# A change to a kernel

A Trainium2 kernel in raw Bass. Each change is traced through the code before it is run; then its result is given, and at the end why.

## The inputs

From the reference program:

~~~python
D_MODEL = 1024
BATCH = 1
SEQ = 256
DEPTH = 2
GRID_W = 64
CTX_LEN = 256
N_MIXERS = 2
N_HEADS = 16
HEAD_DIM = D_MODEL // N_HEADS
NA_KH = 8
NA_KW = 16
NA_QCB = NA_KW
NA_KCB = 2 * NA_KW
WA_KV_HEADS = 4
WA_GROUPS = N_HEADS // WA_KV_HEADS
WA_WINDOW = 128
WA_BLOCK = 128
D_FF = 2816
FFN_RES = 0.5
ROPE_BASE = 10000.0
N_MOD = 9
ALPHA = (2 * DEPTH) ** 0.25
BETA = (8 * DEPTH) ** -0.25
LN_EPS = 1e-5
NEG_INF = -1e30
N_NA_LAYERS = (DEPTH + 1) // 2
N_WA_LAYERS = DEPTH // 2
EPS = 1e-6
FFN_DIM = 1408
Q_BLOCK = 128
SB_HEADS = 4
SB_HEAD_DIM = 64
SB_WIDTH = SB_HEADS * SB_HEAD_DIM
ML_HEADS = 4
ML_HEAD_DIM = 128
ML_WIDTH = ML_HEADS * ML_HEAD_DIM
ML_CHUNK = 128
ML_CONV = 4
ML_FORGET_BIAS_LO = 3.0
ML_FORGET_BIAS_HI = 6.0
MLA_HEADS = 4
MLA_NOPE = 64
MLA_ROPE = 32
MLA_QK = MLA_NOPE + MLA_ROPE
MLA_V = 64
MLA_WIDTH = MLA_HEADS * MLA_V
MLA_Q_RANK = 256
MLA_KV_RANK = 128
ROPE_THETA = 10000.0
N_BRANCH = 3
N_IN = sum(w for _, w in SEGMENTS)
_drawn_inputs = setup_inputs
def setup_inputs(seed=0):
    out = dict(first_inputs(seed))
    for name, value in second_inputs(seed + 1).items():
        if name != "x":
            out[name + "_2"] = value
    return out
def setup_inputs(seed=0):
    import zlib
    import numpy as np
    out = dict(_drawn_inputs(seed))
    spreads = {}
    factors = {'b_mod': 4.81,
     'na_rpb': 8.0,
     'wa_sinks': 8.0,
     'ffn1_norm_2': 4.368,
     'mix_norm_2': 3.165,
     'ml_conv_b_2': 50.69,
     'ml_out_norm_2': 7.252,
     'mla_q_norm_2': 8.0,
     'mla_kv_norm_2': 8.0,
     'mla_q_gain_2': 8.0,
     'mla_k_gain_2': 8.0,
     'ffn2_norm_2': 5.486}
    for name, (base, spread) in spreads.items():
        noise = np.random.default_rng([zlib.crc32(name.encode()), seed]).standard_normal(out[name].shape)
        drawn = base * np.exp(spread * noise) if base else spread * noise
        out[name] = __import__('jax').numpy.asarray(drawn.astype(out[name].dtype))
    for name, factor in factors.items():
        out[name] = (out[name] * factor).astype(out[name].dtype)
    return out
~~~

## The kernel

This version passes the check below. Parts that the changes do not touch are left out, as marked.

~~~python
from contextlib import ExitStack
import numpy as np
import concourse.bass as bass
from concourse import mybir
P = 128
D = 1024
KC = D // P
S = 256
T2 = 2 * S
FF = 2816
HALF = FF // 2
FC = HALF // P
# ... lines 13 to 35 left out
class Tally:
# ... lines 37 to 45 left out
    def at(self, *label):
        label = label[0] if len(label) == 1 else label
        if (self.name, label) not in self.book:
            self.book.setdefault("missing", set()).add((self.name, label))
        return self.sem, self.book.get((self.name, label), 1)
def columns(*widths):
    at, out = 0, {}
# ... lines 53 to 73 left out
        at, n = cols[name]
# ... lines 75 to 152 left out
    for ph in phases.values():
        ph.u0 = u
        u += ph.n
    return phases
def build(nc, A, book):
# ... lines 158 to 169 left out
    banks = ctx.enter_context(nc.psum_tensor("banks", [P, 8, 512], F32))
# ... lines 171 to 262 left out
        at, n = cols[name]
        return table[:, at:at + n]
    def vec2(l, name, k=0, n=1):
        at = VEC2[name][0] + k
# ... lines 267 to 290 left out
    PE_, ACT_, DVE_, POOL_ = tally("pe_step"), tally("act_step"), tally("dve_step"), tally("pool_step")
# ... lines 292 to 311 left out
    def split_lo(dve, u, it=None, early=False):
        if u >= n_units or (it is None and u in split_early and not early):
            return
        n = unit_size[u]
        dve.wait_ge(hi_done, plus(u + 1, 2, it))
        dve.tensor_tensor(wlo[u % 2][:, 0:n], raw[u % 2][:, 0:n], whi[u % 2][:, 0:n].bitcast(F32),
                          ALU.subtract).then_inc(lo_done, 1)
# ... lines 319 to 331 left out
    def split_lo_piece(dve, u, piece):
# ... lines 333 to 340 left out
        else:
            ins.then_inc(*DVE_.up(("first half lo", u)))
    def split_lo_half(dve, u, piece):
# ... lines 344 to 348 left out
        else:
            ins.then_inc(*DVE_.up(("first half lo", u)))
    def sweep(e, ph, one, tail=0):
# ... lines 352 to 418 left out
    def first_latents_pe(pe, u, s):
        pe.wait_ge(*DVE_.at("first half lo", u))
# ... lines 421 to 432 left out
        u0, u1 = ph.u0, ph.u0 + 1
# ... lines 434 to 507 left out
    def start_loads(sp):
        def chunk(n):
# ... lines 510 to 520 left out
        chunk(0)
        load(sp, phases["L0.ffn0.in0"], 0, 0, None)
        residual(0)
        chunk(1)
        chunk(2)
        residual(1)
        chunk(3)
        load(sp, phases["L0.ffn0.in0"], 1, 1, None)
        chunk(4)
        residual(2)
        chunk(5)
        residual(3)
        chunk(6)
        chunk(7)
# ... lines 535 to 547 left out
    def start_units_pe(pe):
        def chunk(u, k):
# ... lines 550 to 561 left out
        for k in range(KC + SECOND_BEHIND):
            if k + SCALES_AHEAD < KC:
                scale_column_pe(pe, k + SCALES_AHEAD)
            if k < KC:
                pe.wait_ge(*DVE_.at("u", 0, k))
                chunk(0, k)
            if k == SECOND_BEHIND:
                start_unit(pe, 1)
            if k >= SECOND_BEHIND:
                chunk(1, k - SECOND_BEHIND)
    def start_vectors_dve(dve, n):
        at = VEC1["b_mod"][0] + n
# ... lines 574 to 578 left out
    def start_dve(dve):
# ... lines 580 to 584 left out
        for n in range(KC):
# ... lines 586 to 590 left out
            if n == 0:
                split_lo(dve, 0)
# ... lines 593 to 595 left out
            if n == 4:
                split_lo(dve, 1, early=True)
# ... lines 598 to 609 left out
        at = VEC1["b_mod"][0]
# ... lines 611 to 819 left out
    def norm_in_parts_dve(dve, s, gated_by, ready):
        u0 = out_of(s).u0
        split_lo(dve, u0 + 3)
# ... lines 823 to 868 left out
        split_lo(dve, u0 + 5, early=True)
# ... lines 870 to 884 left out
    def last_context_dve(dve, i, next_unit):
# ... lines 886 to 905 left out
        if i == 2:
# ... lines 907 to 910 left out
            split_lo(dve, next_unit)
# ... lines 912 to 932 left out
        u0 = out_of(s).u0
# ... lines 934 to 970 left out
        before = None if cc <= 4 else part
# ... lines 972 to 1061 left out
        u0 = phases[f"M{l}.z"].u0
# ... lines 1063 to 1092 left out
        at = VEC2[name][0]
# ... lines 1094 to 1127 left out
    def norm2_dve(dve, s, l, name, x_hi, x_lo):
        u = TAKES[s].u0 + 2
        dve.wait_ge(*ACT_.at("rstd", s))
        for cc in range(KC + 1):
            if cc == 3:
                first_z_dve(dve, l, 0)
                split_lo(dve, u)
# ... lines 1135 to 1160 left out
    seen, at = {}, 0
    for name, ph in phases.items():
# ... lines 1163 to 1165 left out
    WIDE = dict(hi=fhi, lo=flo, a=silu_a, full=hidden)
    NARROW = dict(hi=f2hi, lo=f2lo, a=silu_a2, full=hidden2)
    folded_seen, at = {}, 0
# ... lines 1169 to 1172 left out
        ph = phases[name]
# ... lines 1174 to 1184 left out
    def folded_in_dve(dve, name, s, buf):
        ph = phases[name]
        def one(u, i, it):
            f, g = seen[name] + u - ph.u0, folded_seen[name] + u - ph.u0
            if u == ph.u0:
                if s == 7:
                    split_lo(dve, u + 2)
# ... lines 1192 to 1198 left out
            if u == ph.u0 and s != 7:
                split_lo(dve, u + 2)
# ... lines 1201 to 1204 left out
            if it is not None or ph.u0 < u < ph.u0 + ph.n - 1:
                split_lo(dve, u + 2, it)
            dve.wait_ge(f_hi, plus(f + 1, 2, it))
            dve.tensor_tensor(buf["lo"][:, i, 0:S], buf["full"][:, u % 2, 0:S],
# ... lines 1209 to 1211 left out
        ph = phases[name]
# ... lines 1213 to 1227 left out
        ph = phases[name]
# ... lines 1229 to 1241 left out
    def ffn_in_dve(dve, name, T, buf):
        ph = phases[name]
        def one(u, i, it):
            f = seen[name] + u - ph.u0
            if (T == T2 or u == ph.u0) and (u > ph.u0 or name != "L0.ffn0.in1"):
                split_lo(dve, u + 1, it)
# ... lines 1248 to 1253 left out
            if T == S and (it is not None or u + 1 < ph.u0 + ph.n):
                split_lo(dve, u + 2, it)
            dve.wait_ge(f_hi, plus(f + 1, 2, it))
            dve.tensor_tensor(buf["lo"][:, i, 0:T], buf["full"][:, u % 2, 0:T],
# ... lines 1258 to 1263 left out
    def ffn_out_pe(pe, name, T, buf, s=None):
        ph, before = phases[name], seen[name.replace("out", "in")]
        for i in range(ph.n if s is None else 2):
            start_unit(pe, ph.u0 + i)
            for half in range(2):
                feature_major(pe, ph.u0 + i, half, range(FC), buf["hi"], buf["lo"], T,
                              arrived=(lambda k: (f_split, before + k + 1)) if i + half == 0 else None)\
                    .then_inc(product, 1)
        if s is not None:
            out_in_parts_pe(pe, ph, FC, buf["hi"], buf["lo"], s)
    def out_pe(pe, name, T, x_hi, x_lo, arrived, s=None):
        ph = phases[name]
# ... lines 1276 to 1289 left out
        ph = phases[name]
# ... lines 1291 to 1321 left out
            squares_act(act, s, T, last_evicted(ph), (KC - 1,))
    def out_dve(dve, name, T, gated_by, ready, s=None):
        ph = phases[name]
        for i in range(2 if s in (1, 2, 3, 4) else ph.n):
            u = ph.u0 + i
            if i or name not in ("M0.wo", "M1.wo"):
                split_lo(dve, u + 1)
            if (s in FOLDED or s in FIRST_FOLDED) and i:
                for cc in (2 * i - 2, 2 * i - 1):
                    folded_lo_dve(dve, s, cc) if s in FOLDED else first_lo_dve(dve, s, cc)
            for half in range(2):
                cc = 2 * i + half
                dve.wait_ge(product, 2 * u + half + 1)
                if ready is not None:
                    dve.wait_ge(*ready(cc))
                for kind, a, b in kinds(T):
                    ins = dve.scalar_tensor_tensor(h[:, cc, a:b], banks[:, bank(u, half), a:b], gated_by(cc, kind),
                                                   h[:, cc, a:b], ALU.mult, ALU.add)
                if half == 0 and i == ph.n - 1:
                    ins.then_inc(*DVE_.up(("half of last unit", ph.u0)))
            ins.then_inc(evicted, 1)
            if name in MOD_FIRST:
                for n in range(MODS_PER_UNIT[name]):
                    if name == "L0.ffn0.out0" and i == ph.n - 1 and n == 1:
                        split_lo(dve, u + 2)
                    mod_products(dve, MOD_FIRST[name] + MODS_PER_UNIT[name] * i + n)
            if name == "M0.ffn0.out0" and i == 0:
                rope_angles_dve(dve)
                rope_reduce_dve(dve, 0)
            if name == "M0.ffn0.out0" and i == 1:
                rope_reduce_dve(dve, 1)
        if s in (1, 2, 3, 4):
            norm_in_parts_dve(dve, s, gated_by, ready)
        if s in FOLDED or s in FIRST_FOLDED:
            for cc in (KC - 2, KC - 1):
                folded_lo_dve(dve, s, cc) if s in FOLDED else first_lo_dve(dve, s, cc)
            if s in FIRST_FOLDED:
                split_lo_piece(dve, TAKES[s].u0 + 1, 0)
                split_lo_piece(dve, TAKES[s].u0 + 1, 1)
            else:
                split_lo(dve, TAKES[s].u0 + 1, early=True)
    def gate1(s):
        return lambda cc, kind: vG[:, s, cc, kind:kind + 1]
    def block1_ffn(engine, e, tag, s, T):
        after = dict(s=s + 1, T=T)
        if engine == "pe":
            for half in range(2):
                ffn_in_pe(e, f"{tag}.in{half}", s, T, uhi, ulo)
                ffn_out_pe(e, f"{tag}.out{half}", T, WIDE, s + 1 if half and T == T2 else None)
            if T == S:
                means_pe(e, s + 1, T, last_evicted(phases[f"{tag}.out1"]))
        if engine == "act":
            for half in range(2):
                ffn_in_act(e, f"{tag}.in{half}", T, WIDE)
                if half and T == T2:
                    norm_in_parts_act(e, s + 1)
                else:
                    out_act(e, f"{tag}.out{half}", **(after if half else {}))
        if engine == "dve":
            for half in range(2):
                ffn_in_dve(e, f"{tag}.in{half}", T, WIDE)
                out_dve(e, f"{tag}.out{half}", T, gate1(s),
                        last_evicted(phases[f"{tag}.out0"]) if half else lambda cc: POOL_.at("h", s, cc),
                        s + 1 if half and T == T2 else None)
        if engine == "pool":
            for part in ("in0", "out0", "in1"):
                if f"{tag}.{part}" in MOD_FIRST:
                    mod_loads(e, f"{tag}.{part}")
            if T == T2:
                if s == 3:
                    window_load(e)
                norm_in_parts_pool(e, s + 1)
            else:
                sums_pool(e, s + 1, T, last_evicted(phases[f"{tag}.out1"]), True)
    def window_load(pool):
        pool.wait_ge(mod_done, 2 * (MOD_CHUNKS - KC))
        pool.dma_start(window_tables, A["const_wa"]).then_inc(window_loaded, 16)
    def score_bank(n, side):
        return 4 * ((n + 1) % 2) + side
    def scores_pe(pe, tag, steps, n):
# ... lines 1402 to 1407 stand in the diff
                    mm = pe.matmul(banks[:, score_bank(n, side), 0:steps[n]["n"]], t[q], t[k],
                                   start=(i == 0), stop=(i == 2))
                    if i == 2:
                        mm.then_inc(*PE_.up((tag, "scores", n)))
            return
        for side, t in enumerate(steps[n]["tiles"]):
            pe.matmul(banks[:, score_bank(n, side), 0:steps[n]["n"]], t["q"], t["k"], start=True, stop=True)\
                .then_inc(*PE_.up((tag, "scores", n)))
    def attention_pe(pe, tag, steps):
        def transposes(n):
            w = steps[n]["n"]
            if n >= 1:
                pe.wait_ge(*ACT_.at(tag, "probs_t", n - 1))
            for side in range(2):
                pe.wait_ge(*DVE_.at(tag, "probs", n, side))
                for j in range(w // P):
                    mm = pe.transpose(banks[:, 2 + side, j * P:(j + 1) * P], probs(n, side)[:, j * P:(j + 1) * P],
                                      ident)
                mm.then_inc(*PE_.up((tag, "transposed", n, side)))
        def values(n):
            t = steps[n]
            pe.wait_ge(*ACT_.at(tag, "probs_t", n))
            if t["first"] and t["group"] >= 2:
                pe.wait_ge(*DVE_.at(tag, "out", t["group"] - 2))
            last = t["n"] // P - 1
            for j in range(last + 1):
                for side, tile in enumerate(t["tiles"]):
                    p0, a = tile["at"]
                    mm = pe.matmul(banks[p0:p0 + HD, 6 + t["group"] % 2, a:a + P], tile["v"][j],
                                   probs_t(n, side, t["most"])[:, j * P:(j + 1) * P],
                                   start=(j == 0), stop=(j == last))
            mm.then_inc(*PE_.up((tag, "values", n)))
        N = len(steps)
        for n in range(N + 1):
            if n + 2 < N:
                scores_pe(pe, tag, steps, n + 2)
            if n < N:
                transposes(n)
            if n >= 1:
                values(n - 1)
    def exps_act(act, tag, steps, n):
        w = steps[n]["n"]
        for side, t in enumerate(steps[n]["tiles"]):
            i = 2 * (n % 2) + side
            act.wait_ge(*DVE_.at(tag, "max", n, 1 if t["added"] is None else side))
            if n >= 2:
                act.wait_ge(*PE_.at(tag, "transposed", n - 2, side))
            act.activation(probs(n, side)[:, 0:w], banks[:, score_bank(n, side), 0:w], ACT.Exp, scale=-1.0,
                           bias=small[:, i:i + 1], accum_out=small[:, 4 + i:5 + i])\
                .then_inc(*ACT_.up((tag, "exp", n)))
            if t["sink"] is not None:
                act.activation(small[:, 8 + i:9 + i], t["sink"], ACT.Exp, bias=small[:, i:i + 1])\
                    .then_inc(*ACT_.up((tag, "sink", n, side)))
    def attention_act(act, tag, steps, y_hi, begun):
        N = len(steps)
        for n in range(N + 2):
            if begun <= n < N:
                exps_act(act, tag, steps, n)
            if 1 <= n <= N:
                m = n - 1
                w = steps[m]["n"]
                if m >= 2:
                    act.wait_ge(*PE_.at(tag, "values", m - 2))
                for side in range(2):
                    act.wait_ge(*PE_.at(tag, "transposed", m, side))
                    act.copy(probs_t(m, side, steps[m]["most"])[:, 0:w], banks[:, 2 + side, 0:w])\
                        .then_inc(*ACT_.up((tag, "probs_t", m)))
            if n >= 2 and steps[n - 2]["last"]:
                t = steps[n - 2]
                act.wait_ge(*PE_.at(tag, "values", n - 2))
                w = t["width"]
                act.copy(y_hi[:, t["chunk"], 0:w], banks[:, 6 + t["group"] % 2, 0:w])\
                    .then_inc(*ACT_.up((tag, "out", t["group"])))
    def attention_max_dve(dve, tag, steps, n):
        i, b, w = 2 * (n % 2), score_bank(n, 0), steps[n]["n"]
        lowest, of_rest = small[:, i:i + 2], small[:, 120 + i:122 + i]
        tiles = steps[n]["tiles"]
        if tiles[0]["added"] is None:
            dve.tensor_reduce(lowest, banks[:, b:b + 2, 0:w], AX.X, ALU.min).then_inc(*DVE_.up((tag, "max", n, 1)))
            return
        if tag == "L0":
            dve.tensor_reduce(of_rest, banks[:, b:b + 2, S:w], AX.X, ALU.min).then_inc(*DVE_.up())
            dve.wait_ge(*DVE_.here())
        for side, t in enumerate(tiles):
            if t["added ready"] is not None:
                dve.wait_ge(*t["added ready"])
            if tag == "L0":
                part, floor = banks[:, b + side, 0:S], of_rest[:, side:side + 1]
            else:
                part, floor = banks[:, b + side, :].rearrange("p (a b) -> p a b", a=2), t["sink below"]
            dve.tensor_tensor_reduce(part, part, t["added"], 1.0, floor, ALU.add, ALU.min,
                                     lowest[:, side:side + 1]).then_inc(*DVE_.up((tag, "max", n, side)))
    def attention_dve(dve, tag, steps, y_hi, y_lo):
        N = len(steps)
        for n in range(N + 3):
# ... lines 1503 to 1508 stand in the diff
                total, inv = small[:, 4 + i:6 + i], small[:, 12 + i:14 + i]
                dve.wait_ge(*ACT_.at(tag, "exp", m))
                if steps[m]["tiles"][1]["sink"] is not None:
                    dve.wait_ge(*ACT_.at(tag, "sink", m, 1))
                    dve.tensor_tensor(total, total, small[:, 8 + i:10 + i], ALU.add).then_inc(*DVE_.up())
                    dve.wait_ge(*DVE_.here())
                dve.reciprocal(inv, total).then_inc(*DVE_.up())
                dve.wait_ge(*DVE_.here())
                for side, t in enumerate(steps[m]["tiles"]):
                    pr = probs(m, side)[:, 0:t["n"]]
                    dve.tensor_scalar(pr, pr, inv[:, side:side + 1], None, ALU.mult)\
                        .then_inc(*DVE_.up((tag, "probs", m, side)))
            if n >= 3 and steps[n - 3]["last"]:
                t = steps[n - 3]
                dve.wait_ge(*ACT_.at(tag, "out", t["group"]))
                w = t["width"]
                dve.tensor_tensor(y_lo[:, t["chunk"], 0:w], banks[:, 6 + t["group"] % 2, 0:w],
                                  y_hi[:, t["chunk"], 0:w].bitcast(F32), ALU.subtract)\
                    .then_inc(*DVE_.up((tag, "out", t["group"])))
    def step(tiles, **more):
        n = tiles[0]["n"]
        return dict(tiles=tiles, n=n, **more)
    def na_steps():
        steps = []
        for ck in range(KC):
            for t in range(4):
                k0 = 0 if t < 2 else S
                tiles = []
                for side in range(2):
                    hd, p0 = 2 * ck + side, HD * side
                    tiles.append(dict(
                        q=qT[p0:p0 + HD, ck, t * P:(t + 1) * P], k=kT[p0:p0 + HD, ck, k0:T2], n=T2 - k0,
                        added=na_bias[ck % 2][:, side, t * S:(t + 1) * S] if t < 2 else None, sink=None,
                        v=[vv[:, kt, hd * HD:(hd + 1) * HD] for kt in range(k0 // P, 4)], at=(p0, t * P)))
                    tiles[-1]["added ready"] = POOL_.at("bias", hd, t) if t < 2 else None
                steps.append(step(tiles, group=ck, chunk=ck, first=(t == 0), last=(t == 3), width=T2, most=T2))
        return steps
    def wa_steps():
        steps = []
        for ck in range(KC):
            for t in range(2):
                tiles = []
                for side in range(2):
                    hd = 8 * (ck // 4) + ck % 4 + 4 * side
                    kv, p0 = 2 * (ck // 4) + side, HD * side
                    rows, qs, ks = slice(p0, p0 + HD), slice(t * P, t * P + P), ck // 4
                    tiles.append(dict(
                        **{"q hi": split_hi_of(ck)[rows, qs], "q lo": split_lo_of(ck)[rows, qs],
                           "k hi": split_hi_of(KC + ks)[rows, :], "k lo": split_lo_of(KC + ks)[rows, :]}, n=T2,
                        added=(window_mask[:, P:5 * P].rearrange("p (a b) -> p a b", a=2) if t == 0 else
                               window_mask[:, 0:6 * P].rearrange("p (a b) -> p a b", a=2)[:, :, 0:S]),
                        sink=sinks[:, hd:hd + 1], **{"sink below": sinks_below[:, hd:hd + 1]},
                        v=[vv[:, kt, kv * HD:(kv + 1) * HD] for kt in range(4)], at=(p0, t * P)))
                    tiles[-1]["added ready"] = (mask_loaded, 16)
                steps.append(step(tiles, group=ck, chunk=ck, first=(t == 0), last=(t == 1), width=S, most=T2))
        return steps
    def qkv_pe(pe, tag, s, Tq):
        for what, T in (("q", Tq), ("k", T2)):
            ph = phases[f"{tag}.{what}"]
            first = 0
            if what == "q" and Tq == T2:
                first_two_units_pe(pe, ph, s)
                first = 2
            elif what == "q":
                first_latents_pe(pe, ph.u0, s)
                first = 1
            elif Tq == S:
                for k in range(KC):
                    pe.wait_ge(*DVE_.at("u", s, k, 1))
            for i in range(first, ph.n):
                start_unit(pe, ph.u0 + i)
                for half in range(2):
                    feature_major(pe, ph.u0 + i, half, range(KC), uhi, ulo, T).then_inc(product, 1)
                if tag == "L1" and what == "q" and i < 3:
                    wa_rope_pe(pe, (2 * i - 2, 2 * i - 1))
                if tag == "L1" and what == "k":
                    wa_rope_pe(pe, range(4, KC))
        ph = phases[f"{tag}.v"]
        for i in range(ph.n):
            u = ph.u0 + i
            start_unit(pe, u)
            for tile in range(4):
                if i == ph.n - 1:
                    before_v_tile_pe(pe, tag, tile)
                out = banks[:, bank(u, tile // 2), (tile % 2) * 256:(tile % 2) * 256 + 256]
                mm = token_major(pe, u, out, tile, 0, 256, uhi, ulo)
                if tile % 2:
                    mm.then_inc(product, 1)
        before_v_tile_pe(pe, tag, 4)
    def before_v_tile_pe(pe, tag, tile):
        if tag == "L0":
            if tile == 0:
                scores_pe(pe, tag, na_steps(), 0)
            if tile == 2:
                pe.wait_ge(evicted, phases["L0.v"].u0 + 3)
                scores_pe(pe, tag, na_steps(), 1)
            return
# ... lines 1606 to 1612 stand in the diff
            scores_pe(pe, tag, wa_steps(), 1)
    def qkv_act(act, tag, Tq):
        for what, T, dst, scale in (("q", Tq, qT, -HD ** -0.5), ("k", T2, kT, 1.0)):
            ph = phases[f"{tag}.{what}"]
            ahead = tag == "L1" and what == "q"
            for i in range(ph.n):
                u = ph.u0 + i
                if i == 0 or not ahead:
                    split_hi(act, u + 1)
                if ahead and i < ph.n - 1:
                    split_hi(act, u + 2)
                if ahead and i == 2:
                    context_norm_act(act, 4, range(4, KC))
                for half in range(2):
                    act.wait_ge(product, 2 * u + half + 1)
                    ins = act.activation(dst[:, 2 * i + half, 0:T], banks[:, bank(u, half), 0:T], ACT.Copy, scale=scale)
                ins.then_inc(evicted, 1)
                if tag == "L1" and what == "k":
                    rotated_hi_act(act, range(4))
                if ahead and i < 2:
                    context_norm_act(act, 4, range(2 * i, 2 * i + 2))
        ph = phases[f"{tag}.v"]
        for i in range(ph.n):
# ... lines 1636 to 1642 stand in the diff
                if tag == "L1" and half:
                    act.wait_ge(mod_done, 2 * (MOD_CHUNKS - KC))
                    exps_act(act, tag, wa_steps(), 0)
                act.wait_ge(product, 2 * u + half + 1)
# ... lines 1647 to 1653 stand in the diff
        for what in "qkv":
# ... lines 1655 to 1661 stand in the diff
                if name == "L0.q" and i >= 2:
                    for n in range(2):
                        mod_products(dve, MOD_FIRST[name] + 2 * (i - 2) + n)
                if name in MODS_PER_UNIT:
                    for n in range(MODS_PER_UNIT[name]):
                        mod_products(dve, MOD_FIRST[name] + MODS_PER_UNIT[name] * i + n)
                if name == "L1.q":
# ... lines 1669 to 1674 stand in the diff
        ph = phases[f"{tag}.v"]
        e.wait_ge(evicted, ph.u0 + ph.n)
    def split_hi_of(j):
        return q_parts[:, j, S:T2] if j < KC else k_parts[:, j - KC + 2, 0:T2]
    def split_lo_of(j):
        return q_parts[:, j, 0:S] if j < KC else k_parts[:, j - KC, 0:T2]
    def rotated_full(j):
        return qT[:, j, 0:S] if j < KC else kT[:, j - KC, 0:T2]
    def rotated_hi_act(act, chunks):
        for j in chunks:
            act.wait_ge(*DVE_.at("rotated", j))
            act.copy(split_hi_of(j), rotated_full(j)).then_inc(*ACT_.up(("rotated hi", j)))
    def rotated_lo_dve(dve, chunks):
        for j in chunks:
            dve.wait_ge(*ACT_.at("rotated hi", j))
            dve.tensor_tensor(split_lo_of(j), rotated_full(j), split_hi_of(j).bitcast(F32), ALU.subtract)\
                .then_inc(*DVE_.up(("rotated lo", j)))
    def rope_chunk(j):
        return qT[:, j, 0:S] if j < KC else kT[:, j - KC, 0:S]
    def wa_rope_pe(pe, chunks):
        for j in chunks:
            pe.wait_ge(evicted, phases["L1.q"].u0 + j // 2 + 1)
            if j >= 4:
                pe.wait_ge(*DVE_.at("rotated", j - 4))
            if j == 2:
                pe.wait_ge(*DVE_.at("centred", 4, KC - 1, 1))
            pe.matmul(banks[:, 4 + j % 4, 0:S], c("rope_perm"), rope_chunk(j), start=True, stop=True)\
                .then_inc(*PE_.up(("swapped", j)))
    def wa_rope_dve(dve, units_done):
        chunks = {3: range(4), 4: range(4, KC), 5: (8, 9)}.get(units_done, ())
        for j in chunks:
            x = rope_chunk(j)
            t = sums[:, j % 2, 0:S]
            dve.wait_ge(window_loaded, 16)
            dve.wait_ge(*PE_.at("swapped", j))
            dve.tensor_tensor(t, banks[:, 4 + j % 4, 0:S], c("rope_sin"), ALU.mult).then_inc(*DVE_.up())
# ... lines 1711 to 1717 stand in the diff
            for side in range(2):
                pool.dma_start(na_bias[ck % 2][:, side, :], A["na_rpb"][2 * ck + side])\
                    .then_inc(bias_loaded[ck % 2][side], 16)
        load_pair(0)
        load_pair(1)
        mask = c("na_mask").rearrange("p (o c) -> p o c", o=1).to_broadcast([P, S // GRID_W, GRID_W])
        for ck in range(KC):
            for t in range(2):
                for side in range(2):
                    if t == 0:
                        pool.wait_ge(bias_loaded[ck % 2][side], 16 * (ck // 2 + 1))
                    if ck >= 2:
                        pool.wait_ge(*DVE_.at("L0", "probs", 4 * ck - 5 + 2 * t + side, 1))
                    bias = na_bias[ck % 2][:, side, t * S:(t + 1) * S].rearrange("p (r c) -> p r c", c=GRID_W)
                    pool.tensor_tensor(bias, mask, bias, ALU.subtract).then_inc(*POOL_.up(("bias", 2 * ck + side, t)))
            if 1 <= ck < KC - 1:
                pool.wait_ge(*DVE_.at("L0", "max", 4 * (ck - 1) + 1, 1))
                load_pair(ck + 1)
    Z_KV, Z_CONV, Z_CQ, Z_OSIG, Z_MLV = 3, 4, 8, 9, 11
    def z_evicted(e, l, i):
        e.wait_ge(evicted, phases[f"M{l}.z"].u0 + i + 1)
    def early(l, k):
        return 2 * ((phases[f"M{l}.z"].u0 + 11) % 2) + k
    def late(l, k):
        return 2 * ((phases[f"M{l}.z"].u0 + 12) % 2) + k
    def slot(n, w=8):
        return small[:, 16 + 8 * n:16 + 8 * n + w]
    LF, CUM, FTOT, R_, M_, RMAX, NEGM, EXPARG, EXPS, DEN, RDEN, SS, MNEW, ABS = 0, 1, 2, 3, 4, 5, 6, 7, 9, 11, 13, 14, 15, 16
    QSCALE = 17
    def tc(ap):
        return ap.rearrange("p (t c) -> p t c", t=2)
    sT, w_buf, n_buf = squares, scaled, sums
    def flat(t):
        return t[:].rearrange("p a b -> p (a b)")
    def blocks(ap):
        return ap.rearrange("p (j s) -> p j s", s=P)
    def spread(ap, n):
        return ap.rearrange("p (j o) -> p j o", o=1).to_broadcast([P, n, P])
    def heads(ap):
        return ap.rearrange("p (h t) -> p h t", t=S)
    def over_heads(ap):
        rows = ap.shape[0]
        return ap.rearrange("p (o t) -> p o t", o=1).to_broadcast([rows, 4, S])
    bank_row = banks[:].rearrange("p b n -> p (b n)")
    v_bank = bank_row[:, 6 * 512 + S:7 * 512 + S]
    def sb_bufs(r):
        def pair(ap):
            return ap.rearrange("p (a b) -> p a b", a=2)
        buffers = ((squares[:, :, 0:384], sums[:, :, 0:384], scaled[:, :, 0:384]),
                   (full_u[:, :, 0:384], pair(raw[0][:, KC * 256:FC * 256]), pair(raw[1][:, KC * 256:FC * 256])))
        return banks[:, 4 + 2 * r:6 + 2 * r, 0:384], *buffers[r]
    def sb_z_pe(pe, l, r):
        z_evicted(pe, l, 1)
        for hh in range(2):
            rows = slice(HD * hh, HD * hh + HD)
            pe.matmul(banks[:, 4 + 2 * r + hh, 0:256], sbk[rows, r, 0:P], sbq[rows, r, :], start=True, stop=True)
        for hh in range(2):
            rows = slice(HD * hh, HD * hh + HD)
            mm = pe.matmul(banks[:, 4 + 2 * r + hh, 256:384], sbk[rows, r, P:S], sbq[rows, r, P:S],
                           start=True, stop=True)
        mm.then_inc(*PE_.up(("sb z", l, r)))
    def sb_later_pe(pe, l, r):
        log_keep = sb_bufs(r)[2]
        pe.wait_ge(*DVE_.at("sb keep", l, r))
        for hh in range(2):
            pe.matmul(banks[:, 4 + 2 * r + hh, 0:384], c("tri_strict"), log_keep[:, hh, 0:384], start=True, stop=True)
            mm = pe.matmul(banks[:, 4 + 2 * r + hh, P:S], c("ones"), log_keep[:, hh, 256:384],
                           start=False, stop=True, skip_group_check=True)
        mm.then_inc(*PE_.up(("sb later", l, r)))
    def sb_out_pe(pe, l, r):
        w = sb_bufs(r)[3]
        z_evicted(pe, l, 2)
        pe.wait_ge(*DVE_.at("sb w", l, r))
        out = [banks[HD * hh:HD * hh + HD, 4 + 2 * r, :] for hh in range(2)]
        head = [sbv[:, :, (2 * r + hh) * HD:(2 * r + hh + 1) * HD] for hh in range(2)]
        for hh in range(2):
            pe.matmul(out[hh][:, 0:S], head[hh][:, 0], w[:, hh, 0:256], start=True, stop=True)
        for hh in range(2):
            mm = pe.matmul(out[hh][:, P:S], head[hh][:, 1], w[:, hh, 256:384],
                           start=False, stop=True, skip_group_check=True)
# ... lines 1798 to 2287 left out
        ph = phases[f"M{l}.z"]
# ... lines 2289 to 2360 left out
        ph = phases[f"M{l}.z"]
# ... lines 2362 to 2439 left out
    def mix_dve(dve, l):
        ph = phases[f"M{l}.z"]
        for i in range(ph.n):
            u = ph.u0 + i
            if i > 1:
                split_lo(dve, u + 1)
# ... lines 2446 to 2504 left out
        split_lo(dve, phases[f"M{l}.merge"].u0 + 1)
        ml_y_dve(dve, l, 1)
        ml_y_lo_dve(dve, l, 0)
        split_lo(dve, phases[f"M{l}.merge"].u0 + 2)
# ... lines 2509 to 2511 left out
        ph = phases[f"M{l}.ffn0.out0"]
# ... lines 2513 to 2556 left out
        ph = phases[f"M{l}.merge"]
# ... lines 2558 to 2578 left out
        ph = phases[f"M{l}.merge"]
# ... lines 2580 to 2597 left out
    def merged_dve(dve, l, g):
        for half in range(2):
# ... lines 2600 to 2602 left out
            dve.tensor_tensor(mlo[:, 2 * g + half, :], gated[:, half, 0, :],
                              mhi[:, 2 * g + half, :].bitcast(F32), ALU.subtract)\
                .then_inc(*DVE_.up(("merged lo", l, 2 * g + half)))
    def merge_dve(dve, l):
        ph = phases[f"M{l}.merge"]
        for i in range(ph.n):
            u, g, j = ph.u0 + i, i // 4, i % 4
            if i > 1:
                split_lo(dve, u + 1)
# ... lines 2612 to 2616 left out
            if g:
                dve.wait_ge(*DVE_.at("merged lo", l, 2 * g - 1))
# ... lines 2619 to 2630 left out
        ph = phases[f"M{l}.merge"]
# ... lines 2632 to 2643 left out
        ph = phases["M1.ffn1.out0"]
# ... lines 2645 to 2656 left out
        for name, ph in phases.items():
# ... lines 2658 to 2660 left out
    def _(pe):
# ... lines 2662 to 2671 left out
        attention_pe(pe, "L1", wa_steps())
# ... lines 2673 to 2675 left out
        for l in range(2):
# ... lines 2677 to 2681 left out
            out_pe(pe, f"M{l}.wo", S, mhi, mlo, lambda k: DVE_.at("merged lo", l, k))
# ... lines 2683 to 2695 left out
        attention_act(act, "L1", wa_steps(), uhi, 1)
# ... lines 2697 to 2724 left out
        attention_dve(dve, "L1", wa_steps(), uhi, ulo)
# ... lines 2726 to 2840 left out
def kernel(**inputs):
# ... lines 2842 to 2854 left out
    assert not book.get("missing"), book["missing"]
    result = run_bass_kernel_spmd(nc, [arrays], core_ids=[0]).results[0]["out"]
    return np.asarray(result).transpose(2, 1, 0).reshape(1, S, D)
~~~

## The check

Each version is built for the chip and then run in the instruction-level simulator with its race detector on. The run must end, and the outputs must be finite and agree with the reference within bounds. A version can fail by a data race, a semaphore race, a deadlock, NaN or inf, wrong values, a read of memory that it has not written, or a refusal by the build. The simulator fills memory that was never written with NaN and refuses most reads of bytes that still belong to an earlier tile.

## Change 1, to the kernel above

~~~diff
--- before.py
+++ after.py
@@ -1402,6 +1402,9 @@
         if n >= 2:
             pe.wait_ge(*ACT_.at(tag, "exp", n - 2))
         if tag == "L1":
+            ck = steps[n]["chunk"]
+            pe.wait_ge(*DVE_.at("rotated lo", KC + ck // 4))
+            pe.wait_ge(*DVE_.at("rotated lo", ck))
             parts = (("q hi", "k hi"), ("q hi", "k lo"), ("q lo", "k hi"))
             for i, (q, k) in enumerate(parts):
                 for side, t in enumerate(steps[n]["tiles"]):
@@ -1503,6 +1506,8 @@
             if n < N:
                 dve.wait_ge(*PE_.at(tag, "scores", n))
                 attention_max_dve(dve, tag, steps, n)
+            if tag == "L1" and n == 0:
+                rotated_lo_dve(dve, (*range(1, KC), KC + 1))
             if 1 <= n <= N:
                 m = n - 1
                 i = 2 * (m % 2)
@@ -1606,7 +1611,6 @@
         if tile == 1:
             wa_rope_pe(pe, (8, 9))
         if tile == 3:
-            pe.wait_ge(*DVE_.at("rotated lo", 9))
             scores_pe(pe, tag, wa_steps(), 0)
         if tile == 4:
             pe.wait_ge(evicted, phases["L1.v"].u0)
@@ -1636,7 +1640,7 @@
             u = ph.u0 + i
             split_hi(act, u + 1)
             if tag == "L1":
-                rotated_hi_act(act, range(4, KC))
+                rotated_hi_act(act, range(4, KC + 1))
             for half in range(2):
                 if tag == "L0" and i == ph.n - 1:
                     exps_act(act, tag, na_steps(), half)
@@ -1647,7 +1651,7 @@
                 ins = act.copy(vv[:, 2 * half:2 * half + 2, i * 256:(i + 1) * 256],
                                banks[:, bank(u, half), :].rearrange("p (t n) -> p t n", t=2))
                 if tag == "L1" and half == 0:
-                    rotated_hi_act(act, (8, 9))
+                    rotated_hi_act(act, (9,))
             ins.then_inc(evicted, 1)
     def qkv_dve(dve, tag):
         done = 0
@@ -1655,7 +1659,7 @@
             name = f"{tag}.{what}"
             ph = phases[name]
             for i in range(ph.n):
-                if i == 0 or name != "L1.q":
+                if name != "L1.v" and (i == 0 or name != "L1.q"):
                     split_lo(dve, ph.u0 + i + 1)
                 if name == "L1.q" and i < 2:
                     split_lo(dve, ph.u0 + i + 2)
@@ -1669,6 +1673,8 @@
                     last_context_dve(dve, i, ph.u0 + 4)
                 if tag == "L1":
                     wa_rope_dve(dve, done)
+                if name == "L1.v":
+                    split_lo(dve, ph.u0 + i + 1)
                 done += 1
             vectors_after(dve, name)
     def qkv_done(e, tag):
@@ -1711,7 +1717,8 @@
             dve.tensor_tensor(x, x, c("rope_cos"), ALU.mult).then_inc(*DVE_.up())
             dve.wait_ge(*DVE_.here())
             dve.tensor_tensor(x, x, t, ALU.add).then_inc(*DVE_.up(("rotated", j)))
-        rotated_lo_dve(dve, {4: range(4), 5: range(4, KC + 2)}.get(units_done, ()))
+            if j == KC:
+                rotated_lo_dve(dve, (0, KC))
     def bias_pool(pool):
         pool.wait_ge(mod_done, MODS_BEFORE_ATTENTION)
         def load_pair(ck):
~~~

### Trace

1. The diff hunk by hunk.
- `scores_pe`, tag L1: adds waits on `DVE_` labels `("rotated lo", KC + ck // 4)` and `("rotated lo", ck)` before the score matmuls into `banks[:, score_bank(n, side)]`.
- `attention_dve`: at n == 0 it adds `rotated_lo_dve` for chunks 1..7 and 9, which writes `q_parts` and `k_parts`.
- `before_v_tile_pe`, tile 3: drops the wait on `("rotated lo", 9)`.
- `qkv_act`, v: chunk 8's hi copy moves before the half loop. Chunk 9's stays after half 0.
- `qkv_dve`: for L1.v, `split_lo(u+1)` moves after `wa_rope_dve`.
- `wa_rope_dve`: the lo list after the chunk loop goes. `if j == KC: rotated_lo_dve(dve, (0, KC))` now stands inside the loop.

2. Unit counts. q has 4 units (8 chunks, two per unit), k has one unit (256 columns, chunks 8 and 9), and v has one. `done` is therefore 0..3 at q, 4 at k and 5 at v. `{3: range(4), 4: range(4, KC), 5: (8, 9)}` gives chunks 8 and 9 at v. The new `j == KC` branch runs only there, after chunk 8's add and before chunk 9 begins.

3. Labels: does every waited name have a producer? Lo 0 and 8 come from the rope loop; lo 1..7 and 9 come from attention n = 0. Scores use ck 0..7 and k chunk 8 or 9, so each is produced once. Scores n = 0 and n = 1 (both ck = 0) need 0 and 8; n = 2 needs 1 and 8; n = 8 (ck = 4) needs 4 and 9. No label is missing.

4. Data reads of the split parts: are the hi halves ordered too? `rotated_lo_dve` waits on `ACT_.at("rotated hi", j)` before it writes lo j. A PE wait on lo j therefore also implies that ACT's hi copy of j has landed. That covers "q hi", "q lo", "k hi" and "k lo" for every step.

5. Could the new waits deadlock at v?
- PE runs tile 0, then at tile 1 `wa_rope_pe(pe, (8, 9))`, which waits on "rotated" 4 and 5 (DVE at done = 4) and on the k eviction.
- DVE at done = 5 waits on swapped 8, writes "rotated" 8, then waits on hi 0 and hi 8.
- ACT did hi 0..3 after k, and now does 4..8 before waiting on v's product. Its hi 8 waits only on "rotated" 8, which DVE has already issued. No cycle there.
- DVE then does chunk 9 and `split_lo(u+1)`. The latter waits on `hi_done`, which ACT's `split_hi(act, u + 1)` raised at the top of v.
- ACT's hi 9 follows the half 0 copy, which needs only PE tiles 0 and 1.

6. Attention start. ACT's `exps_act(act, tag, wa_steps(), 0)` needs max 0, which DVE issues at n = 0 ahead of the added lo list. The list needs hi 1..7 and hi 9, all issued by ACT before that exp. PE's scores 2 needs exp 0 and lo 1; DVE reaches lo 1 without needing scores 1. The printed lines show no cycle. The lines ahead of the L1 call of `attention_dve` are left out.

7. The dropped wait on lo 9: what else did it cover besides the data of k chunk 9? Before the change DVE issued chunk 8, chunk 9 and then lo 4..9, so lo 9 followed every read of the rope results. Those lie in PSUM: `pe.matmul(banks[:, 4 + j % 4, 0:S], c("rope_perm"), ...)` puts swapped 8 in bank 4 and swapped 9 in bank 5.

Scores 0 go to `score_bank(0, side)` = 4 * (1 % 2) + side, so bank 4 for side 0 and bank 5 for side 1, columns 0:512. Both overlap the rope outputs, in columns 0:256.

8. DVE's order at done = 5, by hand:
- wait swapped 8; multiply reading `banks[:, 4, 0:S]`; cos multiply; add, raising "rotated" 8;
- lo 0, then lo 8, raising `("rotated lo", 8)`;
- wait swapped 9; multiply reading `banks[:, 5, 0:S]` with `rope_sin`; cos multiply; add, raising "rotated" 9.

PE at tile 3 now waits for lo 8 and lo 0. Both are met by the increment of lo 8, which comes before the bank 5 read in DVE's stream.

9. Does any other PE wait stand between lo 8 and the bank 5 write? In `scores_pe`, `if n >= 2` does not fire for n = 0. The diff covers lines 1402 to 1407 whole, and the tile branches at 1606 to 1612 whole; with the lo 9 wait removed, only the two new waits remain. `wa_rope_pe` at tile 1 waits for "rotated" 4 and 5, which are earlier still. `token_major` is left out, but tile 3's call follows `scores_pe`, and at tile 2 nothing printed names chunk 9. Bank 4 is safe, since its read precedes lo 8.

Bank 5 is therefore written by PE (`start=True`, side 1, first of three products) with no order against DVE's read of swapped 9. The Trainium skill's PSUM page says that a TensorE write and a VectorE read of one bank and quadrant at once raise a collision, and that PSUM is to be guarded by semaphore per bank. The pair also touches the same bytes: if PE wins, DVE multiplies scores by `rope_sin`, and k chunk 9 is corrupted.

10. Remaining places, briefly. Scores 1 use banks 0 and 1 behind `evicted` of L1.v.u0, unchanged. Scores 2 reuse banks 4 and 5 behind exp 0, which follows max 0, after chunk 9's read. The late lo writes read `qT` and `kT`; L0 attention uses these as plain operands alongside `probs`, so the two would not share bytes. The aliases of `q_parts` and `k_parts` are left out.

The moved `split_lo(u+1)` writes `wlo[(u+1) % 2]`, later than before, so its write hazard only shrinks.

11. Weighing. No deadlock, missing label or operand problem shows in the printed lines. The fault met first is the unordered pair on bank 5 at L1.v tile 3: PE's score write for side 1 against DVE's read of swapped 9, left open by removing the lo 9 wait while lo 8 was moved ahead of chunk 9. The missing order holds on every schedule, so a race detector should report it even where timing keeps the numbers right. Wrong values rank below, since they depend on timing. The forecast is a data race.

Verdict before the run: it fails with a data race (chance of passing: 4 in 100).

### Result

The version failed with a data race.

~~~text
PsumBankConflict: PSUM bank conflict (core 0): PE WRITE(banks) and the earlier DVE READ(banks) both use PSUM bank 5, partitions 0-31, and nothing orders them: the earlier instruction is DVE instruction #1168 and engine PE is only synchronized with DVE instructions through #1167.
Prior Instruction I-21183 : DVE TensorTensor wait:S[pe_step]>=194 out=[dt.float32@sums_set+512:[[1024, 128], [1, 256]]] in=[dt.float32@banks_set+2560:[[4096, 128], [1, 256]], dt.float32@mod_slot_set+256:[[2048, 128], [1, 256]]] op=AluOpType.mult  update:S[dve_step]++1
Current Instruction I-7096 :  PE Matmult out=[dt.float32@banks_set+2560:[[4096, 128], [1, 512]]] in=[dt.float32r@k_parts_set+263168:[[4096, 64], [1, 512]], dt.float32r@q_parts_set+262400:[[4096, 64], [1, 128]]] start_tensor_calc=True stop_tensor_calc=False tile_size=(64, 128) tile_position=(64, 0) 
~~~

## Trying a fix

Step 9 of the trace found this: PE's score matmul for side 1 writes `banks_set+2560`, bank 5, while DVE #1168, the `rope_sin` multiply of swapped 9, still reads it. PE is synchronized only through #1167, lo 8. PE needs a wait past that read.

~~~diff
--- before.py
+++ after.py
@@ -1612,4 +1612,5 @@
             wa_rope_pe(pe, (8, 9))
         if tile == 3:
+            pe.wait_ge(*DVE_.at("rotated", 9))
             scores_pe(pe, tag, wa_steps(), 0)
         if tile == 4:
~~~

"rotated" 9 is raised by the last add of chunk 9, after the bank 5 read, so the write is ordered. DVE reaches it with swapped 9 from tile 1 and hi 0 and hi 8, which ACT issues before waiting on v's product; no cycle appears. Lo 1..7 and 9 stay late. The remaining risk is an alias in left-out lines that the late lo passes touch, which the first race could have hidden. Chance of passing: 87 in 100.

The patched version passed the check.

The run confirms that the wait on "rotated" 9 closes the bank 5 conflict and that no alias fault shows behind it; it was not run on a chip. The patch cures the fault. It gives up only the overlap of scores 0 with chunk 9's rotation, and a label on the `rope_sin` multiply would have spared the wait for the `rope_cos` multiply and the add. No run tested the moved `split_lo` alone.

## Why change 1 failed

The PSUM page of the Trainium skill gives the rule: two engines that touch one PSUM bank and quadrant need an order between them. Before the change the tile 3 wait on `("rotated lo", 9)` supplied it, because at `done` = 5 DVE computed lo 4 to 9 only after chunks 8 and 9 were both rotated.

A chip could be harmed too: by that page such a collision raises `PSUM_COLLISION` and the colliding reader mostly gets wrong data.

The trace in hindsight. Steps 7 to 9 decided it, and they hold: they matched `4 + j % 4` with `score_bank(0, side)`, placed lo 8 before the bank 5 read, and found no other PE wait.

Step 10's remark that `qT` and `kT` share no bytes with `probs` was a guess over left-out allocations, and step 6 left the lines ahead of the L1 call of `attention_dve` open. The patched version keeps the late lo list and the moved `split_lo`, and it passed in the simulator, so neither doubt hid a fault that this check reports. The pass does not show that no bytes are shared, since an overlap that is ordered, with no read of bytes that still belong to the other tensor, would pass too.

To carry over. When a wait on a late result is replaced by waits on earlier ones, list every read and write that the old wait also covered, in PSUM and in SBUF. Compare the bytes and the PSUM banks that the waiting engine touches next with those accesses.
